# A change to a kernel

A Trainium2 kernel in raw Bass. Each change is traced through the code before it is run; then its result is given, and at the end why.

## The inputs

From the reference program:

~~~python
D_MODEL = 1024
BATCH = 1
SEQ = 512
DEPTH = 1
POOL_WINDOWS = (2, 4, 8, 16)
POOL_GROUPS = len(POOL_WINDOWS)
POOL_WIDTH = D_MODEL
POOL_GROUP = POOL_WIDTH // POOL_GROUPS
SGU_CHUNK = 128
SGU_WIDTH = D_MODEL
SGU_HEADS = 8
SGU_HEAD_DIM = SGU_WIDTH // SGU_HEADS
N_BRANCHES = 2
IN_WIDTH = POOL_WIDTH + 2 * SGU_WIDTH + N_BRANCHES * D_MODEL
D_FF = 2816
CONV_WIDTH = 3
PLE_DIM = 256
EPS = 1e-6
DEPTH_2 = 2
N_MIXERS = 2
A_HEADS = 16
A_KV_HEADS = 2
A_HEAD_DIM = 64
WINDOW = 128
BLOCK = 128
NUM_BUCKETS = 32
MAX_DISTANCE = 128
B_HEADS = 16
Q_LORA = 256
KV_LORA = 128
QK_NOPE = 64
QK_ROPE = 32
V_DIM = 64
ROPE_BASE = 10000.0
NEG = -1e30
N_A_LAYERS = (DEPTH_2 + 1) // 2
N_B_LAYERS = DEPTH_2 // 2
A_IN_COLS = (A_HEADS + 2 * A_KV_HEADS) * A_HEAD_DIM
B_IN_COLS = Q_LORA + KV_LORA + QK_ROPE
_drawn_inputs = setup_inputs
def setup_inputs(seed=0):
    out = dict(first_inputs(seed))
    for name, value in second_inputs(seed + 1).items():
        if name != "x":
            out[name + "_2"] = value
    return out
def setup_inputs(seed=0):
    import zlib
    import numpy as np
    out = dict(_drawn_inputs(seed))
    spreads = {}
    factors = {'sgu_norm': 8.0,
     'b_spatial': 3.188,
     'conv_b': 3.411,
     'ple_norm': 6.614,
     'a_q_gain_2': 6.822,
     'a_k_gain_2': 6.367,
     'a_sinks_2': 3.137,
     'b_q_norm_2': 8.0,
     'b_kv_norm_2': 5.158,
     'b_q_gain_2': 8.0,
     'b_k_gain_2': 7.998}
    for name, (base, spread) in spreads.items():
        noise = np.random.default_rng([zlib.crc32(name.encode()), seed]).standard_normal(out[name].shape)
        drawn = base * np.exp(spread * noise) if base else spread * noise
        out[name] = __import__('jax').numpy.asarray(drawn.astype(out[name].dtype))
    for name, factor in factors.items():
        out[name] = (out[name] * factor).astype(out[name].dtype)
    return out
~~~

## The kernel

This version passes the check below. Parts that the changes do not touch are left out, as marked.

~~~python
import math
from contextlib import ExitStack
import numpy as np
import concourse.bass as bass
from concourse import mybir
F32 = mybir.dt.float32
F32R = mybir.dt.float32r
BF16 = mybir.dt.bfloat16
I32 = mybir.dt.int32
ALU = mybir.AluOpType
ACT = mybir.ActivationFunctionType
AX = mybir.AxisListType
T, D, DFF = 512, 1024, 2816
# ... lines 14 to 27 left out
    def at(self, name):
        if name in self.events:
            return self.events[name]
        assert not self.final, name
        return None, 0
# ... lines 33 to 38 left out
    def __init__(self, table, engine, sem, step=1):
        self.table, self.engine, self.sem, self.step, self.n = table, engine, sem, step, 0
    def up(self, *names, free=None):
        self.n += self.step
        event = (self.sem, self.n)
        if not self.table.final:
            for name in names:
                assert name not in self.table.events, name
                self.table.events[name] = event
            for name in free if isinstance(free, list) else [free] if free else []:
                self.table.vacant.setdefault(name, []).append(event)
        self.table.latest[self.engine] = event
        return self.sem, self.step
# ... lines 52 to 54 left out
    def wait_ge(self, sem, value):
        if value and self.known.get(sem.name, 0) < value:
            self.known[sem.name] = value
            self.e.wait_ge(sem, value)
# ... lines 59 to 63 left out
class Ring:
    def __init__(self, slots, home, before):
        self.slots, self.home, self.before = list(slots), home, before
# ... lines 67 to 73 left out
    def part(self, k):
        other = Ring(self.slots[-k:], self.home, self.before)
        other.holder = self.holder[-k:]
# ... lines 77 to 142 left out
def order(tiles):
    steps, home, before = [], {}, {}
# ... lines 145 to 178 left out
    def dense(names, n, K, src, vi=0, base=0, kw=0, scaled=False, wide=False, ring=None, frees=None):
# ... lines 180 to 191 left out
    def scale(names):
# ... lines 193 to 536 left out
def out_partial(name, src, bases, keys, ring, next_tile, norm_step, add_x, do, after=None, sums=None, late=8):
    units = [(j, c) for j in range(4) for c in range(8)]
    held = {}
    def run(n):
        for j, c in units[:n]:
            base = bases[j % len(bases)]
            if c == 0:
                held[j] = next_tile(name, j, 1)
            b = ring.take((name, j, c))
            do("dense", b, held[j], 0, 2, src, keys(), base, c, None)
            norm_step()
            add_x(c, b, 1.0)
            for x in [c - 1] * (j == 3 and c > 0) + [c] * (j == 3 and c == 7):
                if after:
                    after(x)
                if x < late:
                    sums(x)
            if c == 7:
                do("used", held[j])
        del units[:n]
# ... lines 557 to 584 left out
        for hp in range(2):
# ... lines 586 to 737 left out
        for part in range(3) if i < 16 else ():
# ... lines 739 to 783 left out
def build(nc, a, out, ctx):
# ... lines 785 to 788 left out
    at, maybe = table.at, table.maybe
    def signal(engine, name, step=1):
# ... lines 791 to 793 left out
    steps, home, before = order(tiles)
    X = sb("X", [128, 8, T])
    Hh, Hl = sb("Hh", [128, 8, T], F32R), sb("Hl", [128, 8, T], F32R)
    Ph, Pl = sb("Ph", [128, 16, T], F32R), sb("Pl", [128, 16, T], F32R)
# ... lines 798 to 819 left out
    gq_a, gk_a, gq_b, gk_b = sm[:, 5:6], sm[:, 6:7], sm[:, 7:8], sm[:, 8:9]
# ... lines 821 to 832 left out
    w_hi, pair_hi, act_out = signal("act", "s_w_hi"), signal("act", "s_pair_hi"), signal("act", "s_act_out")
    w_lo, pair_lo, dve_out = signal("dve", "s_w_lo"), signal("dve", "s_pair_lo"), signal("dve", "s_dve_out")
    x_new = signal("dve", "s_x_new")
    w_lo_pool, pool_out = signal("pool", "s_w_lo_pool"), signal("pool", "s_pool_out")
    landed = {n: signal("dma", "d_" + n, 16) for n in (
        "x0", "x1", "par", "sm", "pos", "pos2", "rb", "ws", "p", "fill", "bw", "out", "bias0", "bias1", "raw0", "raw1")}
    def f(ap):
        return ap.bitcast(F32)
    def bank(name):
        return BANK[home[name]][:, :]
# ... lines 843 to 872 left out
    vh, vl = (W[:, 0:8, :].rearrange("p a b -> p (a b)").rearrange("p (n d) -> p n d", n=4) for W in (Ph, Pl))
# ... lines 874 to 883 left out
    own_rows = pki[:, 304:308].bitcast(F32)
    qt = mflat(0, 2).rearrange("p (n d) -> p n d", n=4)
    QB = [qt[:, n, :] for n in range(4)] + [mflat(2, 8)[:, 2688:2944]]
    SS = [mflat(2, 8)[:, 896 * i:896 * i + 896] for i in range(3)]
    kd = mflat(6, 8).rearrange("p (n g u d) -> p n g u d", n=4, g=2, u=2)
    BR = [Z[:, 1024 * i:1024 * i + 896] for i in range(2)]
    SEG = [(0, 128), (128, 384), (384, 640), (640, 896)]
    TURNED = [((0, 0), (0, 1), (1, 1), (1, 2)), ((2, 2), (2, 3), (3, 3))]
# ... lines 892 to 898 stand in the diff
    ssq, rq, rms = small[:, 16:32], small[:, 32:48], small[:, 64:80]
    def pflat(W, a, b):
        return W[:, :, :].rearrange("p a b -> p (a b)")[:, a:b]
    kr = krt[:, :].rearrange("p (n d) -> p n d", n=4)
    krot, kr_t0, kr_t1 = (pki[:, 128 * i:128 * i + 128].bitcast(F32).rearrange("p (n d) -> p n d", n=4) for i in range(3))
    v_scale, v_shift, y_scale = pkf[:, 0:16], pkf[:, 16:32], pkf[:, 32:48]
    lat, lat2, rs4sq = pkf[:, 48:56], pkf[:, 56:64], pkf[:, 64:68]
    fac = [pkf[:, 112 + 16 * x:128 + 16 * x] for x in range(2)]
    ss, ny_v, ny_y = ([pkf[:, z + 16 * x:z + 16 + 16 * x] for x in range(2)] for z in (144, 208, 240))
# ... lines 908 to 911 left out
    PT = [[[pflat(W, 1536 + 1280 * y + z0, 1536 + 1280 * y + z1) for W in (Ph, Pl)]
           for z0, z1 in ((0, 512), (512, 1024), (1024, 1280))] for y in range(2)]
    vB = [[pflat(W, 4096 + 768 * x, 4864 + 768 * x).rearrange("p (n w) -> p n w", n=4) for W in (Ph, Pl)]
          for x in range(4)]
    OB = [(Hh[:, c, :], Hl[:, c, :]) for c in range(4)] + [(Ph[:, q, :], Pl[:, q, :]) for q in (14, 15, 0, 1)]
# ... lines 917 to 926 left out
    def weights(n, vi):
        o, k, w, _ = tiles[n][2][vi]
        return tuple(W[:, n % 3, o:o + k * w].rearrange("p (k w) -> p k w", k=k) for W in (Wh, Wl))
# ... lines 930 to 934 left out
    def act_pair(src):
        return (Ph, Pl) if src == "P" else (Hh, Hl)
    def pe_program(pe):
        mm, turn = pe.e.matmul, pe.e.transpose
        def mm3(o, lh, ll, rh, rl, start, stop):
            mm(o, ll, rh, start=start, stop=False)
            mm(o, lh, rl, start=False, stop=False)
            return mm(o, lh, rh, start=False, stop=stop)
# ... lines 943 to 946 left out
        def four(o, src, part=128):
# ... lines 948 to 950 left out
        def project(o, W, c0, w, blocks, stride, K, src, keys):
            for q, b in enumerate(blocks):
                for k in range(K):
                    pe.wait_ge(*at(keys[k]))
                    last = mm3(o[:, stride * q:stride * q + w], src[0][:, k, 128 * b:128 * b + 128],
                               src[1][:, k, 128 * b:128 * b + 128], W[0][:, k, c0:c0 + w], W[1][:, k, c0:c0 + w],
                               k == 0, k == K - 1)
            return last
        for kind, *s in steps:
# ... lines 960 to 965 left out
            elif kind == "params":
# ... lines 967 to 969 left out
                for i, n in enumerate((99, 88, 88)):
# ... lines 971 to 985 left out
            elif kind == "dense":
                b, n, vi, K, src, keys, base, c, frees = s
# ... lines 988 to 991 left out
                cc = slice(128 * c, 128 * c + 128)
                for k in range(K):
                    pe.wait_ge(*at(keys[base + k]))
                    ins = mm3(o, wh[:, k, cc], wl[:, k, cc], xh[:, base + k, :], xl[:, base + k, :], k == 0, k == K - 1)
                    if frees:
                        ins.then_inc(*bank_full.up(("h_read", frees, k), *([b] if k == K - 1 else [])))
                if not frees:
                    ins.then_inc(*bank_full.up(b))
            elif kind == "dense_wide":
                names, n, vi, K, src, keys, base, c0 = s
# ... lines 1002 to 1004 left out
                for k0, k1 in ((0, K - 2), (K - 2, K)):
                    for c, b in enumerate(names):
                        o = vacant(b)
                        cc = slice(128 * (c0 + c), 128 * (c0 + c) + 128)
                        for k in range(k0, k1):
                            pe.wait_ge(*at(keys[base + k]))
                            ins = mm3(o, wh[:, k, cc], wl[:, k, cc], xh[:, base + k, :], xl[:, base + k, :], k == 0,
                                      k == K - 1)
                        if k1 == K:
                            ins.then_inc(*bank_full.up(b))
            elif kind == "dense_wpool":
# ... lines 1016 to 1019 left out
                for k in (2 * g, 2 * g + 1):
                    pe.wait_ge(*at(keys[k]))
                    ins = mm3(o, wh[:, k, 128 * c:128 * c + 128], wl[:, k, 128 * c:128 * c + 128], Ph[:, k, :],
                              Pl[:, k, :], k == 2 * g, k == 2 * g + 1)
                ins.then_inc(*bank_full.up(b))
            elif kind in ("norm_cols", "norm_rows"):
# ... lines 1026 to 1028 left out
                for n in range(4):
                    ins = mm(o[:, n:n + 1], SQ[:, 128 * n:128 * n + 128], ones[:, 0:1], start=True, stop=True)
                ins.then_inc(*bank_full.up(("b_cols", nv)))
            elif kind == "norm2_cols":
# ... lines 1033 to 1036 left out
                for i, q in enumerate((SQ, SQ2)):
                    for n in range(4):
                        ins = mm(o[:, 4 * i + n:4 * i + n + 1], q[:, 128 * n:128 * n + 128], ones[:, 0:1], start=True,
                                 stop=True)
                ins.then_inc(*bank_full.up(("b_cols", nv)))
            elif kind == "norm_spread":
# ... lines 1043 to 1045 left out
                mm(o, ones[:, :], tmp(("t_diag", nv)), start=True, stop=True).then_inc(
                    *bank_full.up(("b_spread", nv), free=("t_diag", nv)))
            elif kind == "norm2_x":
# ... lines 1049 to 1051 left out
                mm(o, ones[:, :], tmp(("t_diag1", nv)), start=True, stop=True).then_inc(
# ... lines 1053 to 1066 left out
            elif kind == "mix":
# ... lines 1068 to 1071 left out
                for q in range(4):
                    sl, hc = slice(128 * q, 128 * q + 128), slice(128 * h, 128 * h + 128)
                    ins = mm3(o[:, sl], vh[:, q, hc], vl[:, q, hc], WS[:, 0, sl], WS[:, 1, sl], True, True)
# ... lines 1075 to 1080 left out
            elif kind == "bias_sum":
# ... lines 1082 to 1085 left out
                for half in range(2):
                    q0 = 64 * half + 16 * v
                    for j in range(3):
                        ins = mm(o, steps_h[:, j, 64 - 64 * half:192 - 64 * half],
# ... lines 1090 to 1092 left out
            elif kind == "out_tile":
                i, v0, v1 = s
                for c, ver in enumerate((v0, v1)):
# ... lines 1096 to 1109 left out
            elif kind == "a_k_turn":
                g, = s
                pe.wait_ge(*at("a_kd"))
                o = vacant(("a_kt", g))
                four(o, lambda n: kd[:, n, g, :, :].rearrange("p u d -> p (u d)")).then_inc(*bank_full.up(("a_kt", g)))
            elif kind == "a_q_turn":
                g, hp = s
                pe.wait_ge(*at(("a_qn", g)))
                o = vacant(("a_qt", g, hp))
# ... lines 1119 to 1127 stand in the diff
                    o = vacant(("a_s", h, m))
# ... lines 1129 to 1135 stand in the diff
                S = SS[h % 3]
                pe.wait_ge(*at(("a_scaled", h)))
                o = vacant(("a_t", h, m))
                for i, (j, n) in enumerate(TURNED[m]):
                    z = SEG[n][0] + 128 * (j - max(n - 1, 0))
                    ins = turn(o[:, 128 * i:128 * i + 128], S[:, z:z + 128], ident[:, :])
                ins.then_inc(*bank_full.up(("a_t", h, m)))
            elif kind == "a_values":
# ... lines 1144 to 1149 left out
                pe.wait_ge(*at("a_pad"))
                half = slice(0, 128) if odd else slice(64, 192)
                for j in (0, 2, 1, 3):
                    _, m, z, w, q0 = SPAN[j]
                    ins = mm3(o[:, q0:q0 + w], vP[0][:, j, kv, half], vP[1][:, j, kv, half], Ph[:, slot + m, z:z + w],
                              Pl[:, slot + m, z:z + w], not odd and j == 0, bool(odd and j == 3))
                ins.then_inc(*bank_full.up(("a_v", h)))
            elif kind == "b_latent":
# ... lines 1158 to 1161 left out
                cc = slice(0, 128) if i == 2 else slice(128 * i, 128 * i + 128)
                for k in range(8):
                    pe.wait_ge(*at(keys[k]))
                    ins = mm3(o, wh[:, k, cc], wl[:, k, cc], Hh[:, k, :], Hl[:, k, :], k == 0, k == 7)
                ins.then_inc(*bank_full.up(("b_c", i)))
            elif kind == "b_kr":
# ... lines 1168 to 1170 left out
                for k in range(8):
                    pe.wait_ge(*at(keys[k]))
                    ins = mm3(o[0:32, :], wh[:, k, 128:160], wl[:, k, 128:160], Hh[:, k, :], Hl[:, k, :], k == 0, k == 7)
                ins.then_inc(*bank_full.up(("b_kr",)))
            elif kind == "b_sumsq":
# ... lines 1176 to 1180 left out
                for n in range(4):
                    for i in rows:
                        ins = mm(o[:, n:n + 1], tmp(("t_bc", i))[:, 128 * n:128 * n + 128], ones[:, 0:1],
# ... lines 1184 to 1191 left out
            elif kind == "b_unit":
# ... lines 1193 to 1196 left out
                if u < 2:
                    ins = project(o, weights(n, 0), 192 * x, 192, (2 * half, 2 * half + 1), 256, 2, (Ph, Pl),
                                  [("b_cT", 0), ("b_cT", 1)])
                else:
                    ins = project(o, weights(n, 1), 256 * x, 256, (2 * half, 2 * half + 1), 256, 1,
                                  (Ph[:, 2:3, :], Pl[:, 2:3, :]), [("b_cT", 2)])
# ... lines 1203 to 1210 left out
            elif kind == "b_scores":
                h, part = s
                (qh, ql), (kh, kl) = QK[h % 2]
# ... lines 1214 to 1216 left out
                for n, z in PARTS_B[part]:
                    L, qs = 128 * (n + 1), slice(128 * n, 128 * n + 128)
                    mm(o[:, z:z + L], ql[0:96, qs], kh[0:96, 0:L], start=True, stop=False)
                    mm(o[:, z:z + L], qh[0:96, qs], kl[0:96, 0:L], start=False, stop=False)
                    ins = mm(o[:, z:z + L], qh[0:96, qs], kh[0:96, 0:L], start=False, stop=True)
                ins.then_inc(*bank_full.up(("b_s", h, part)))
            elif kind == "b_turns":
# ... lines 1224 to 1227 left out
                for i, (j, n) in enumerate(TURNED_B[part]):
                    ins = turn(o[:, 128 * i:128 * i + 128], E[n][:, 128 * j:128 * j + 128], ident[:, :])
                ins.then_inc(*bank_full.up(("b_t", h, part), free=[("t_e", 2), ("t_e", 3)] if (h, part) == (14, 2) else ()))
            elif kind == "b_values":
# ... lines 1232 to 1240 left out
                half = slice(64, 192) if odd else slice(0, 128)
                for j in (0, 1, 2, 3):
                    part, z, w = SPAN_B[j]
                    ph, pl = (t[:, z:z + w] for t in PT[h % 2][part])
                    ins = mm3(o[:, 512 - w:512], vh_[:, j, half], vl_[:, j, half], ph, pl, not odd and j == 0,
                              bool(odd and j == 3))
                ins.then_inc(*bank_full.up(("b_v", h)))
            elif kind == "b_out":
# ... lines 1249 to 1252 left out
                cc = slice(128 * (c % 4), 128 * (c % 4) + 128)
                for k in range(4):
                    pe.wait_ge(*at(("hb", 4 * i + k)))
                    oh, ol = OB[4 * i + k]
                    ins = mm3(o, wh[:, k, cc], wl[:, k, cc], oh, ol, k == 0, k == 3)
                ins.then_inc(*bank_full.up(b))
    def act_program(act):
        run = act.e.activation
# ... lines 1261 to 1267 left out
        for kind, *s in steps:
            if kind == "mark":
                table.alias((s[0], "act"), "act")
            elif kind == "split":
                n, _ = s
                for i, (x, y) in enumerate(halves(n)):
# ... lines 1274 to 1276 left out
                    run(Wh[:, n % 3, x:y], RAW[:, n % 2, x:y], ACT.Copy).then_inc(*w_hi.up(("w_hi", n, i)))
# ... lines 1278 to 1287 left out
            elif kind == "x_in":
                c, = s
                if c % 2:
                    act.wait_ge(*at(("b_xin", c)))
                    run(X[:, c, :], bank(("b_xin", c)), ACT.Copy).then_inc(*act_out.up(("x", 0, c), free=("b_xin", c)))
            elif kind == "h_pair":
# ... lines 1294 to 1296 left out
                act.wait_ge(*maybe(("h_read", ver, c) if ver == "s0" else ("h_read", ver)))
                if gname is None:
                    act.wait_ge(*at("gains2"))
                run(Hh[:, c, :], X[:, c, :], ACT.Copy, scale=gain_of(gname, c, base)).then_inc(
# ... lines 1301 to 1310 left out
            elif kind == "stats2":
                c, xver = s
                act.wait_ge(*at(("x", xver, c)))
                if c == 0:
                    all_gone("sgu_done")
                    act.wait_ge(*at("pk"))
                    run(SQ2, X[:, c, :], ACT.Square, scale=gain("final_norm", c)).then_inc(
                        *act_out.up(("sq2", 0), ("x_sq2", xver, c)))
                else:
                    run(vacant(("t_sq2", c)), X[:, c, :], ACT.Square, scale=gain("final_norm", c)).then_inc(
                        *act_out.up(("sq2_in", c), ("x_sq2", xver, c)))
            elif kind == "norm_spread":
# ... lines 1323 to 1327 left out
                run(RVIEW[R], bank(("b_spread", nv)), ACT.Copy).then_inc(
                    *act_out.up(("R", nv), free=("b_spread", nv)))
            elif kind == "pool":
# ... lines 1331 to 1333 left out
                run(z0, bank(("pool", g, c)), ACT.Copy).then_inc(*act_out.up(("pool_in", g, c), free=("pool", g, c)))
# ... lines 1335 to 1337 left out
                run(Ph[:, q, :], src, ACT.Copy).then_inc(*pair_hi.up(("p_hi", q, s[2])))
            elif kind == "pool_scale":
                b, q, ver = s
                act.wait_ge(*at(b))
                run(Ph[:, q, :], bank(b), ACT.Copy, scale=gain("pool_scale", q - 8)).then_inc(
                    *pair_hi.up(("p_hi", q, ver)))
            elif kind == "pair":
# ... lines 1345 to 1348 left out
                run(Ph[:, q, :], tmp(name) if src == "tmp" else bank(name), ACT.Copy).then_inc(
                    *pair_hi.up(("p_hi", q, ver)))
# ... lines 1351 to 1354 left out
            elif kind == "v":
# ... lines 1356 to 1359 left out
                for q in range(2):
                    ins = run(vv[:, 256 * q:256 * q + 256], o[:, 256 * q:256 * q + 256], ACT.Gelu,
                              scale=rs4[:, 2 * half + q:2 * half + q + 1])
# ... lines 1363 to 1365 left out
                run(vh[:, 2 * half:2 * half + 2, 256 * i:256 * i + 256], vv.rearrange("p (q d) -> p q d", q=2),
                    ACT.Copy).then_inc(*pair_hi.up(("v_hi", i, half)))
# ... lines 1368 to 1372 left out
            elif kind == "ws_pair":
# ... lines 1374 to 1377 left out
                run(WS[:, 0, :], tmp(("t_ws", h)), ACT.Copy).then_inc(*pair_hi.up(("ws_hi", h)))
            elif kind == "mix":
# ... lines 1380 to 1382 left out
                run(Ph[:, 8 + h, :], tmp(("t_mix", h)), ACT.Copy).then_inc(*pair_hi.up(("p_hi", 8 + h, ver)))
# ... lines 1384 to 1387 left out
            elif kind == "branch_b":
# ... lines 1389 to 1391 left out
                run(Ph[:, c, :], M[:, c, :], ACT.Copy).then_inc(*pair_hi.up(("p_hi", c, ver)))
            elif kind == "bias_sum":
# ... lines 1394 to 1399 left out
                run(Z[:, 512 * v:512 * v + 512], bank(b), ACT.Copy).then_inc(*act_out.up(("bias_part", ch, v), free=b))
# ... lines 1401 to 1404 left out
            elif kind == "conv":
                b, t, cc = s
                act.wait_ge(*at(("scaled", b)))
                run(vacant(t), bank(b), ACT.Identity, bias=convp(-1, cc), scale=convp(2, cc)).then_inc(
# ... lines 1409 to 1413 left out
            elif kind == "ple":
# ... lines 1415 to 1418 left out
                run(M[:, c, :], bank(("ple", c)), ACT.Copy).then_inc(*act_out.up(("ple_m", c), free=("ple", c)))
# ... lines 1420 to 1423 left out
            elif kind == "out_tile":
# ... lines 1425 to 1427 left out
                run(out_m(i)[:, :, 128:256], bank(("b_out", i, 1)).rearrange("p (n d) -> p n d", n=4), ACT.Copy).then_inc(
# ... lines 1429 to 1436 left out
            elif kind == "a_kv":
# ... lines 1438 to 1443 left out
                for q in range(2):
                    ins = run(sq[:, q], bv[:, q, 0:2, :], ACT.Square, scale=rs4[:, 2 * half + q:2 * half + q + 1])
                ins.then_inc(*act_out.up(("a_ksq", half)))
                for q in range(2):
                    n = 2 * half + q
                    ins = run(vP[0][:, n, :, 64:128], bv[:, q, 2:4, :], ACT.Copy, scale=rs4[:, n:n + 1])
                ins.then_inc(*pair_hi.up(("a_v_hi", half)))
                if half:
                    run(sm[:, 13:14], mhalf, ACT.Exp)
            elif kind == "a_q_out":
# ... lines 1454 to 1457 left out
                run(sq, o, ACT.Square, scale=rs4[:, b:b + 1]).then_inc(*act_out.up(("a_qsq", g, b)))
                u = 4 * g + b
                if u == 4:
                    act.wait_ge(*at(("a_kt", 1)))
                if u > 4:
                    act.wait_ge(*at(("a_qt", (u - 5) // 4, 1)))
                run(QB[u % 5], o, ACT.Copy, scale=rs4[:, b:b + 1]).then_inc(
                    *act_out.up(("a_q", g, b), free=("aq", g, b)))
            elif kind == "a_k_turn":
                g, = s
                act.wait_ge(*at(("a_kt", g)))
                run(Ph[:, g, :], bank(("a_kt", g)), ACT.Copy, scale=gk_a).then_inc(*pair_hi.up(("a_kT_hi", g)))
            elif kind == "a_q_turn":
# ... lines 1471 to 1479 stand in the diff
                nm, sums_, es = (sm[:, 160 + x + 4 * i:164 + x + 4 * i] for i in (1, 2, 3))
                for n, (z0, z1) in enumerate(SEG):
                    if n % 2 == 0:
                        act.wait_ge(*at(("a_biased", h, n // 2)))
                    run(S[:, z0:z1], S[:, z0:z1], ACT.Exp, bias=nm[:, n:n + 1], scale=-1.0, accum_out=sums_[:, n:n + 1])
                run(es, nm, ACT.Exp, bias=sinkc[:, h:h + 1]).then_inc(*act_out.up(("a_exp", h)))
            elif kind == "a_pt":
                h, m, q, _ = s
# ... lines 1488 to 1491 left out
                run(Ph[:, q, 0:w], bank(("a_t", h, m))[:, 0:w], ACT.Copy).then_inc(*pair_hi.up(("a_pt_hi", h, m)))
            elif kind == "b_begin":
                all_gone(("norm", "b"))
            elif kind == "b_latent":
# ... lines 1496 to 1499 left out
                run(Ph[:, i, :], bank(("b_c", i)), ACT.Copy, scale=g).then_inc(*pair_hi.up(("b_cT_hi", i)))
                run(sq, bank(("b_c", i)), ACT.Square).then_inc(*act_out.up(("b_csq", i)))
            elif kind == "b_kr":
                t = vacant(("t_kr",))
                act.wait_ge(*at(("b_kr",)))
                run(t[0:32, :], bank(("b_kr",))[0:32, :], ACT.Copy).then_inc(*act_out.up("b_kr_raw", free=("b_kr",)))
                run(sm[:, 13:14], mhalf, ACT.Exp)
            elif kind == "b_kr_turn":
                act.wait_ge(*at(("b_krt",)))
                act.wait_ge(*at(("rs4", "b")))
                for n in range(4):
                    ins = run(kr[:, n, :], bank(("b_krt",))[:, 32 * n:32 * n + 32], ACT.Copy, scale=rs4[:, n:n + 1])
                ins.then_inc(*act_out.up("b_krn", free=("b_krt",)))
            elif kind == "b_unit":
                g, u, _ = s
                x, half = g % 2, u % 2
                tb = slice(2 * half, 2 * half + 2)
                o, t = bank(("b_u", g, u)), vacant(("t_bu", g, u))
                act.wait_ge(*at(("b_u", g, u)))
                if u < 2:
# ... lines 1520 to 1524 left out
                    run(qts[x][:, tb, :, :].rearrange("p n h d -> p n (h d)"), src, ACT.Copy).then_inc(
                        *act_out.up(("b_uqk", g, u), free=("b_u", g, u)))
                else:
# ... lines 1528 to 1532 left out
                    run(kts[x][:, tb, :, 0:64], b4[:, :, :, 0:64], ACT.Copy).then_inc(*act_out.up(("b_uqk", g, u)))
# ... lines 1534 to 1536 left out
                    for q in range(2):
                        n = 2 * half + q
                        dst = vB[g % 4][0][:, n, :].rearrange("p (h d) -> p h d", d=64)[:, 0:3:2, :]
                        ins = run(dst, b4[:, q, :, 64:128], ACT.Copy, scale=lat[:, 4 + n:5 + n])
                    ins.then_inc(*pair_hi.up(("b_v_hi", g, u)))
            elif kind == "b_qk":
# ... lines 1543 to 1548 left out
                run(QK[h % 2][e][0][0:96, :], bank((name, h))[0:96, :], ACT.Copy, scale=g[0:96, :]).then_inc(
                    *pair_hi.up((name + "_hi", h)))
            elif kind == "b_exp":
# ... lines 1552 to 1555 left out
                for part in (1, 2) if late else (0,):
                    act.wait_ge(*at(("b_max", h, part)))
                    for n, z in PARTS_B[part]:
                        ins = run(E[n], E[n], ACT.Exp, bias=nmax[h % 2][:, n:n + 1], scale=-1.0,
                                  accum_out=sums[:, y + n:y + n + 1])
                    ins.then_inc(*act_out.up(("b_exp", h, part)))
            elif kind == "b_pt_hi":
# ... lines 1563 to 1567 left out
                run(PT[h % 2][part][0], bank(("b_t", h, part))[:, 0:w], ACT.Copy).then_inc(
                    *pair_hi.up(("b_pT_hi", h, part)))
            elif kind == "b_attended":
                c, = s
                act.wait_ge(*at(("b_v", 2 * c + 1)))
                run(OB[c][0], bank(("b_o", c)), ACT.Copy).then_inc(*pair_hi.up(("hb_hi", c)))
    def dve_program(dve):
        tt, ts, stt, copy, reduce = (dve.e.tensor_tensor, dve.e.tensor_scalar, dve.e.scalar_tensor_tensor,
# ... lines 1576 to 1584 left out
        def rsqrt(dst, src, n, name, free=None):
# ... lines 1586 to 1591 left out
        def root(dst, name):
# ... lines 1593 to 1599 left out
            for i in range(3):
# ... lines 1601 to 1603 left out
                stt(u, u, -0.5, v, ALU.mult, ALU.mult).then_inc(*dve_out.up((name, i, "vy2")))
                dve.wait_ge(*at((name, i, "vy2")))
                stt(dst, u, 1.5, dst, ALU.add, ALU.mult).then_inc(*dve_out.up(name if i == 2 else (name, i + 1)))
# ... lines 1607 to 1611 left out
        def low_of(name, q, ver, src, hi, free):
            dve.wait_ge(*at(hi))
            tt(Pl[:, q, :], src, f(Ph[:, q, :]), ALU.subtract).then_inc(*pair_lo.up(("p", q, ver), free=free))
        for kind, *s in steps:
            if kind == "mark":
                table.alias((s[0], "dve"), "dve")
            elif kind == "split":
                n, low = s
                if low == "dve":
                    for i, (x, y) in enumerate(halves(n)):
# ... lines 1622 to 1624 left out
                        tt(Wl[:, n % 3, x:y], RAW[:, n % 2, x:y], f(Wh[:, n % 3, x:y]), ALU.subtract).then_inc(
# ... lines 1626 to 1637 left out
            elif kind == "h_pair":
                ver, c, xver, gname, base = s
                dve.wait_ge(*at(("h_hi", ver, c)))
                stt(Hl[:, c, :], X[:, c, :], gain_of(gname, c, base), f(Hh[:, c, :]), ALU.mult, ALU.subtract).then_inc(
# ... lines 1642 to 1660 left out
            elif kind == "norm2_cols":
# ... lines 1662 to 1671 left out
                stt(v2, v1, EPS, v2, ALU.mult, ALU.add).then_inc(*dve_out.up(("r12", "mean")))
# ... lines 1673 to 1689 left out
            elif kind == "pool":
# ... lines 1691 to 1703 left out
                stt(src[:, 16:16 + w], src[:, 16:16 + w], float(w), rinv[:, 0:w], ALU.mult, ALU.mult).then_inc(
                    *dve_out.up(("pool_head", g, c)))
                dve.wait_ge(*at(("pool_head", g, c)))
                stt(src[:, 16:528], src[:, 16:528], 1.0 / w, z[0][:, 16:528], ALU.mult, ALU.subtract).then_inc(
                    *dve_out.up(("pool_mean", g, c)))
                low_of("p", q, ver, src[:, 16:528], ("p_hi", q, ver), [("t_pool", g, c, i) for i in range(3)])
            elif kind == "pool_scale":
                b, q, ver = s
                dve.wait_ge(*at(("p_hi", q, ver)))
                stt(Pl[:, q, :], bank(b), gain("pool_scale", q - 8), f(Ph[:, q, :]), ALU.mult, ALU.subtract).then_inc(
# ... lines 1714 to 1731 left out
            elif kind == "v":
# ... lines 1733 to 1735 left out
                tt(ll, tmp(("t_v", i, half)).rearrange("p (q d) -> p q d", q=2), f(hh), ALU.subtract).then_inc(
# ... lines 1737 to 1747 left out
            elif kind == "ws_pair":
# ... lines 1749 to 1756 left out
                tt(WS[:, 1, :], t, f(WS[:, 0, :]), ALU.subtract).then_inc(*pair_lo.up(("ws", h), free=("t_ws", h)))
# ... lines 1758 to 1776 left out
            elif kind == "bias_table":
# ... lines 1778 to 1786 left out
                tt(d, rb2[:, 0:16], rb2[:, 16:32], ALU.subtract).then_inc(*dve_out.up(("drb_rest", 0)))
                dve.wait_ge(*at("own_rows"))
                for j in range(3):
# ... lines 1790 to 1797 left out
                    if j < 2:
                        tt(d, d, step_of, ALU.subtract).then_inc(*dve_out.up(("drb_rest", j + 1)))
            elif kind == "bias_compare":
# ... lines 1801 to 1807 left out
                stt(Gv, keys, lo, pkf[:, 256:384].unsqueeze(2).broadcast_to([128, 128, GU]), ALU.add,
# ... lines 1809 to 1816 left out
            elif kind == "conv":
# ... lines 1818 to 1820 left out
                stt(v[:, 1:T], o[:, 0:T - 1], convp(1, cc), v[:, 1:T], ALU.mult, ALU.add).then_inc(
                    *dve_out.up(("conv1", t)))
                dve.wait_ge(*at(("conv1", t)))
                stt(v[:, 2:T], o[:, 0:T - 2], convp(0, cc), v[:, 2:T], ALU.mult, ALU.add).then_inc(
# ... lines 1825 to 1830 left out
            elif kind == "add_x":
# ... lines 1832 to 1836 left out
                stt(X[:, c, :], bank(b), factor, X[:, c, :], ALU.mult, ALU.add).then_inc(*x_new.up(("x", ver, c), free=b))
# ... lines 1838 to 1857 left out
            elif kind == "trig":
# ... lines 1859 to 1866 left out
                all_gone(("norm", "s1"))
# ... lines 1868 to 1879 left out
                stt(r, kk, -c1, ang, ALU.mult, ALU.add).then_inc(*dve_out.up("rest1"))
                dve.wait_ge(*at("rest1"))
                stt(r, kk, -c2, r, ALU.mult, ALU.add).then_inc(*dve_out.up("rest2"))
                dve.wait_ge(*at("rest2"))
                stt(r, kk, -c3, r, ALU.mult, ALU.add).then_inc(*dve_out.up("rest3"))
# ... lines 1885 to 1892 left out
            elif kind == "tables":
# ... lines 1894 to 1896 left out
                for e, row in enumerate((grow_q, grow_k)):
# ... lines 1898 to 1902 left out
                    stt(sg[:, :, 0:16], sn4, -1.0, g2.broadcast_to([128, 4, 16]), ALU.mult, ALU.mult)
# ... lines 1904 to 1909 left out
            elif kind == "a_kv":
# ... lines 1911 to 1917 left out
                for q in range(2):
                    n = 2 * half + q
                    ins = stt(vP[1][:, n, :, 64:128], bv[:, q, 2:4, :], rs4[:, n:n + 1], f(vP[0][:, n, :, 64:128]),
                              ALU.mult, ALU.subtract)
                ins.then_inc(*pair_lo.up(("a_v_lo", half)))
# ... lines 1923 to 1945 left out
                for b0, b1 in ((0, 4),) if g == 0 else ((0, g - 1), (g - 1, g), (g, 4)):
                    if b0 == b1:
                        continue
                    first = (4 * g + b0) % 5
                    qv = QB[4] if first == 4 else qt[:, first:first + b1 - b0, :].rearrange("p n d -> p (n d)")
                    qv = qv.rearrange("p (m d) -> p m d", d=64)
                    ins = tt(qv, qv, rq[:, 4 * b0:4 * b1].unsqueeze(2).broadcast_to([128, 4 * (b1 - b0), 64]), ALU.mult)
                ins.then_inc(*dve_out.up(("a_qn", g)))
# ... lines 1954 to 1968 stand in the diff
                nm = sm[:, 164 + x:168 + x]
                dve.wait_ge(*at("a_sinks"))
                for m in range(2):
                    o = bank(("a_s", h, m))
                    dve.wait_ge(*at(("a_s", h, m)))
                    dve.wait_ge(*at(("bias", h)))
                    if h > 1:
                        dve.wait_ge(*at(("a_t", h - 3, 1) if h > 2 else ("a_kt", 1)))
# ... lines 1977 to 1981 left out
                    ins.then_inc(*dve_out.up(("a_biased", h, m), free=("a_s", h, m)))
# ... lines 1983 to 1990 left out
            elif kind == "a_pt":
# ... lines 1992 to 1994 left out
                tt(Pl[:, q, 0:w], bank(("a_t", h, m))[:, 0:w], f(Ph[:, q, 0:w]), ALU.subtract).then_inc(
                    *pair_lo.up(("p", q, ver), free=("a_t", h, m)))
            elif kind == "b_begin":
                all_gone(("norm", "b"))
            elif kind == "b_latent":
# ... lines 2000 to 2003 left out
                stt(Pl[:, i, :], bank(("b_c", i)), g, f(Ph[:, i, :]), ALU.mult, ALU.subtract).then_inc(
                    *pair_lo.up(("b_cT", i), free=("b_c", i)))
# ... lines 2006 to 2020 left out
            elif kind == "b_factors":
                e, = s
                cols, both = slice(4 * e, 4 * e + 4), slice(8 * e, 8 * e + 8)
# ... lines 2024 to 2048 left out
            elif kind == "b_unit":
# ... lines 2050 to 2058 left out
                if u > 1:
                    b4 = bank(("b_u", g, u)).rearrange("p (n h d) -> p n h d", n=2, h=2)
                    dve.wait_ge(*at(("b_v_hi", g, u)))
                    for q in range(2):
                        n = 2 * half + q
                        hi, lo_ = (W[:, n, :].rearrange("p (h d) -> p h d", d=64)[:, 0:3:2, :] for W in vB[g % 4])
                        ins = stt(lo_, b4[:, q, :, 64:128], lat[:, 4 + n:5 + n], f(hi), ALU.mult, ALU.subtract)
                    ins.then_inc(*pair_lo.up(("b_v_lo", g, u), free=("b_u", g, u)))
            elif kind == "b_qk":
# ... lines 2068 to 2071 left out
                stt(lo_[0:96, :], bank((name, h))[0:96, :], g[0:96, :], f(hi[0:96, :]), ALU.mult, ALU.subtract).then_inc(
                    *pair_lo.up((done, h), free=(name, h)))
# ... lines 2074 to 2091 left out
            elif kind == "b_pt_lo":
# ... lines 2093 to 2096 left out
                tt(lo_, bank(("b_t", h, part))[:, 0:w], f(hi), ALU.subtract).then_inc(
                    *pair_lo.up(("b_pT", h, part), free=("b_t", h, part)))
# ... lines 2099 to 2103 left out
            elif kind == "b_attended":
                c, = s
                dve.wait_ge(*at(("hb_hi", c)))
                tt(OB[c][1], bank(("b_o", c)), f(OB[c][0]), ALU.subtract).then_inc(
                    *pair_lo.up(("hb", c), free=("b_o", c)))
    def pool_program(pool):
        memset, select, tt = pool.e.memset, pool.e.affine_select, pool.e.tensor_tensor
        for kind, *s in steps:
            if kind == "mark":
                table.alias((s[0], "pool"), "pool")
            elif kind == "consts":
                memset(ident[:, :], 0.0).then_inc(*pool_out.up("ident0"))
# ... lines 2116 to 2123 left out
                select(out=ident[:, :], in_=ident[:, :], compare_op=ALU.not_equal, fill=1.0, base=0, pattern=[[-1, 128]],
                       channel_multiplier=1).then_inc(*pool_out.up("ident"))
                memset(maskb[:, :], 0.0).then_inc(*pool_out.up("maskb0"))
# ... lines 2127 to 2132 left out
                memset(TMP[:, :, 0:16], 0.0).then_inc(*pool_out.up("const"))
            elif kind == "split":
                n, low = s
                if low == "pool":
                    for i, (x, y) in enumerate(halves(n)):
# ... lines 2138 to 2140 left out
                        tt(Wl[:, n % 3, x:y], RAW[:, n % 2, x:y], f(Wh[:, n % 3, x:y]), ALU.subtract).then_inc(
                            *w_lo_pool.up(*([("w_lo", n)] if i else [])))
            elif kind == "stats":
                nv, c, _ = s
                if c and nv != "mix":
                    pool.wait_ge(*at(("sq_in", nv, c)))
                    pool.wait_ge(*at(("sq", nv, c - 1)))
                    tt(SQ, SQ, tmp(("t_sq", nv, c)), ALU.add).then_inc(
                        *pool_out.up(("sq", nv, c), free=("t_sq", nv, c)))
            elif kind == "stats2":
                c, _ = s
                if c:
                    pool.wait_ge(*at(("sq2_in", c)))
                    pool.wait_ge(*at(("sq2", c - 1)))
                    tt(SQ2, SQ2, tmp(("t_sq2", c)), ALU.add).then_inc(*pool_out.up(("sq2", c), free=("t_sq2", c)))
            elif kind == "v_norm":
                pool.wait_ge(*at("ws_landed"))
                select(out=wsp, in_=wsp, compare_op=ALU.is_ge, fill=0.0, base=0, pattern=[[0, 8], [-1, 128]],
                       channel_multiplier=1).then_inc(*pool_out.up("ws_masked"))
            elif kind == "bias_consts":
                for event in gone("sgu_done"):
                    pool.wait_ge(*event)
                rows_ = Z[:, 0:128].rearrange("p (n k) -> p n k", n=4)
                for k in range(32):
                    ins = memset(rows_[:, :, k:k + 1], BND[k])
                ins.then_inc(*pool_out.up("bounds"))
                memset(rb2[:, 16:32], 0.0).then_inc(*pool_out.up("rb_zero"))
# ... lines 2168 to 2173 stand in the diff
                ins.then_inc(*pool_out.up("a_pad"))
            elif kind == "a_q_norm":
                g, = s
                pool.wait_ge(*at(("a_qss", g, 3)))
                if g:
                    pool.wait_ge(*at(("a_rq", g - 1)))
                tt(rms, ssq, eps64.broadcast_to([128, 16]), ALU.add).then_inc(*pool_out.up(("a_qss_in", g)))
                pool.wait_ge(*at(("a_qss_in", g)))
                if g:
                    pool.wait_ge(*at(("a_qn", g - 1)))
                tt(rq, rms, mhalf.broadcast_to([128, 16]), ALU.pow).then_inc(*pool_out.up(("a_rq", g)))
            elif kind == "a_norm":
# ... lines 2186 to 2191 left out
                tt(v, v, rs[:, 1:4].unsqueeze(2).broadcast_to([128, 3, 256]), ALU.mult).then_inc(
                    *pool_out.up(("a_scaled", h)))
            elif kind == "b_begin":
                for event in gone(("norm", "b")):
                    pool.wait_ge(*event)
                for x in range(4):
                    for W in vB[x]:
                        ins = memset(f(W[:, :, 64:128]), 0.0)
                ins.then_inc(*pool_out.up("b_pad"))
            elif kind == "b_rotate":
# ... lines 2202 to 2213 left out
                tt(t2, q[:, :, :, 64:80], s_[:, :, :, 16:32], ALU.mult).then_inc(
                    *pool_out.up(("b_rot_products", g)))
                pool.wait_ge(*at(("b_rot_products", g)))
                tt(q[:, :, :, 64:80], t0[:, :, :, 0:16], t1, ALU.add)
                tt(q[:, :, :, 80:96], t0[:, :, :, 16:32], t2, ALU.add).then_inc(*pool_out.up(("b_rot", g)))
            elif kind == "b_norm":
# ... lines 2220 to 2231 left out
                tt(v, ss[g % 2][:, c0:c1], v_scale[:, c0:c1], ALU.mult).then_inc(*pool_out.up(("b_y", g, c0, "scaled")))
                pool.wait_ge(*at(("b_y", g, c0, "scaled")))
                tt(v, v, v_shift[:, c0:c1], ALU.add).then_inc(*pool_out.up(("b_y", g, c0, "mean")))
                pool.wait_ge(*at(("b_y", g, c0, "mean")))
                tt(y, v, mhalf.broadcast_to([128, c1 - c0]), ALU.pow).then_inc(*pool_out.up(("b_y", g, c0)))
                pool.wait_ge(*at(("b_y", g, c0)))
                tt(fac[g % 2][:, c0:c1], y, y_scale[:, c0:c1], ALU.mult).then_inc(
                    *pool_out.up(*([("b_Fk", g)] if c1 == 16 else []), *([("b_F", g)] if c0 == 0 else [])))
            elif kind == "b_scale":
# ... lines 2241 to 2252 left out
                tt(kf[:, :, 0:64], kf[:, :, 0:64], fk.unsqueeze(2).broadcast_to([128, 8, 64]), ALU.mult).then_inc(
                    *pool_out.up(("b_ks", g)))
            elif kind == "b_sum":
# ... lines 2256 to 2260 left out
                ins.then_inc(*pool_out.up(("b_scaled", h)))
    def out_m(i):
        return M[:, 2 * i:2 * i + 2, :].rearrange("p a b -> p (a b)").rearrange("p (n d) -> p n d", n=4)
    def sp_program(sp):
        dma = sp.e.dma_start
        pos = flat(a["positions_2"])
        for kind, *s in steps:
            if kind == "load":
# ... lines 2269 to 2272 left out
                for i, (o, k, w, src) in enumerate(parts):
# ... lines 2274 to 2276 left out
            elif kind == "x_load":
                half, = s
                sl = slice(512 * half, 512 * half + 512)
# ... lines 2280 to 2282 left out
            elif kind == "small_loads":
# ... lines 2284 to 2290 left out
                for name, d in (("a_q_gain_2", gq_a), ("a_k_gain_2", gk_a)):
# ... lines 2292 to 2294 left out
                for i, (name, d, row) in enumerate((("b_q_gain_2", gq_b, grow_q), ("b_k_gain_2", gk_b, grow_k))):
# ... lines 2296 to 2355 left out
    for one in programs:
# ... lines 2357 to 2361 left out
    for one, engine in zip(programs, (nc.tensor, nc.scalar, nc.vector, nc.gpsimd, nc.sync)):
# ... lines 2363 to 2384 left out
~~~

## The check

Each version is built for the chip and then run in the instruction-level simulator with its race detector on. The run must end, and the outputs must be finite and agree with the reference within bounds. A version can fail by a data race, a semaphore race, a deadlock, NaN or inf, wrong values, a read of memory that it has not written, or a refusal by the build. The simulator fills memory that was never written with NaN and refuses most reads of bytes that still belong to an earlier tile.

## Change 1, to the kernel above

~~~diff
--- before.py
+++ after.py
@@ -892,7 +892,8 @@
     SPAN = [(0, 0, 0, 256, 0), (1, 0, 256, 256, 128), (2, 1, 0, 256, 256), (3, 1, 256, 128, 384)]
     vP = [W[:, 13:16, :].rearrange("p a b -> p (a b)").rearrange("p (n g w) -> p n g w", n=4, g=2) for W in (Ph, Pl)]
     QT = [(Ph[:, 3, :], Pl[:, 3, :]), (WS[:, 0, :], WS[:, 1, :]), (Ph[:, 12, :], Pl[:, 12, :]),
-          (Ph[:, 2, :], Pl[:, 2, :])]
+          ]
+    KB = (Ph[:, 2, :], Pl[:, 2, :])
     nsink = small[:, 48:64]
     ssk, rk = small[:, 0:8], small[:, 8:16]
     rk4 = rk.rearrange("p (n g) -> p n g", n=4)
@@ -1119,9 +1120,8 @@
                 four(o, lambda n: QB[(4 * g + n) % 5][:, 128 * hp:128 * hp + 128]).then_inc(*bank_full.up(("a_qt", g, hp)))
             elif kind == "a_scores":
                 h, = s
-                part = slice(64 * (h % 2), 64 * (h % 2) + 64)
-                qh, ql = QT[h // 2 % 4]
-                kh, kl = Ph[:, h // 8, :], Pl[:, h // 8, :]
+                q = QT[h // 2 % 3][h % 2]
+                kh, kl = Ph[:, h // 8, :], KB[h // 8] if h % 2 else Pl[:, h // 8, :]
                 pe.wait_ge(*at(("a_qT", h // 2)))
                 pe.wait_ge(*at(("a_kT", h // 8)))
                 for m in range(2):
@@ -1129,7 +1129,8 @@
                     for n in (2 * m, 2 * m + 1):
                         qs, ks = slice(128 * n, 128 * n + 128), slice(128 * max(n - 1, 0), 128 * (n + 1))
                         s0, s1 = (z - SEG[2 * m][0] for z in SEG[n])
-                        ins = mm3(o[:, s0:s1], qh[part, qs], ql[part, qs], kh[part, ks], kl[part, ks], True, True)
+                        mm(o[:, s0:s1], q[:, qs], kl[:, ks], start=True, stop=False)
+                        ins = mm(o[:, s0:s1], q[:, qs], kh[:, ks], start=False, stop=True)
                     ins.then_inc(*bank_full.up(("a_s", h, m)))
             elif kind == "a_turns":
                 h, m = s
@@ -1471,9 +1472,11 @@
                 g, hp = s
                 c = 2 * g + hp
                 act.wait_ge(*at(("a_qt", g, hp)))
-                if c > 3:
-                    act.wait_ge(*at(("a_s", 2 * c - 7, 1)))
-                run(QT[c % 4][0], bank(("a_qt", g, hp)), ACT.Copy, scale=gq_a).then_inc(*pair_hi.up(("a_qT_hi", c)))
+                if c > 2:
+                    act.wait_ge(*at(("a_s", 2 * c - 5, 1)))
+                for x, part in enumerate((slice(0, 64), slice(64, 128))):
+                    ins = run(QT[c % 3][x][part, :], bank(("a_qt", g, hp))[part, :], ACT.Copy, scale=gq_a[part, :])
+                ins.then_inc(*pair_hi.up(("a_qT_hi", c)))
             elif kind == "a_exp":
                 h, = s
                 S, x = SS[h % 3], 16 * (h % 4)
@@ -1954,15 +1957,20 @@
             elif kind == "a_k_turn":
                 g, = s
                 dve.wait_ge(*at(("a_kT_hi", g)))
-                stt(Pl[:, g, :], bank(("a_kt", g)), gk_a, f(Ph[:, g, :]), ALU.mult, ALU.subtract).then_inc(
-                    *pair_lo.up(("a_kT", g), free=("a_kt", g)))
+                dve.wait_ge(*at("a_zero"))
+                for W, part in ((Pl[:, g, :], slice(0, 64)), (KB[g], slice(64, 128))):
+                    ins = stt(W[part, :], bank(("a_kt", g))[part, :], gk_a[part, :], f(Ph[part, g, :]), ALU.mult,
+                              ALU.subtract)
+                ins.then_inc(*pair_lo.up(("a_kT", g), free=("a_kt", g)))
             elif kind == "a_q_turn":
                 g, hp = s
                 c = 2 * g + hp
-                qh, ql = QT[c % 4]
+                low, high = slice(0, 64), slice(64, 128)
                 dve.wait_ge(*at(("a_qT_hi", c)))
-                stt(ql, bank(("a_qt", g, hp)), gq_a, f(qh), ALU.mult, ALU.subtract).then_inc(
-                    *pair_lo.up(("a_qT", c), free=("a_qt", g, hp)))
+                for q, part, other in zip(QT[c % 3], (low, high), (high, low)):
+                    ins = stt(q[other, :], bank(("a_qt", g, hp))[part, :], gq_a[part, :], f(q[part, :]), ALU.mult,
+                              ALU.subtract)
+                ins.then_inc(*pair_lo.up(("a_qT", c), free=("a_qt", g, hp)))
             elif kind == "a_soft":
                 h, = s
                 S, B, x = SS[h % 3], BR[h % 2], 16 * (h % 4)
@@ -2168,6 +2176,8 @@
             elif kind == "a_begin":
                 for event in gone(("norm", "a")):
                     pool.wait_ge(*event)
+                memset(f(Pl[:, 0:3, :]), 0.0)
+                memset(f(KB[0]), 0.0).then_inc(*pool_out.up("a_zero"))
                 for W in vP:
                     memset(f(W[:, :, :, 0:64]), 0.0)
                     ins = memset(f(W[:, :, :, 128:192]), 0.0)
~~~

### Trace

1. The hunks, in diff order.
- Views: `QT` drops from four entries to three (Ph/Pl 3, WS 0/1, Ph/Pl 12). `KB = (Ph[:, 2, :], Pl[:, 2, :])` takes over the old fourth entry.
- PE `a_scores`: `q = QT[h // 2 % 3][h % 2]`. The key low part is `KB[h // 8]` for odd h and `Pl[:, h // 8, :]` for even h. Two full 128-row matmuls replace three 64-row ones.
- ACT `a_q_turn`: the reuse wait becomes `c > 2`, `("a_s", 2 * c - 5, 1)`. Two half-partition copies are made, and the second one signals.
- DVE `a_k_turn`: new wait on `a_zero`, then two half writes into Pl[:, g] and KB[g].
- DVE `a_q_turn`: two half writes whose output half is the opposite of the input half.
- Pool `a_begin`: two memsets, Pl 0:3 and Ph 2. The second one signals `a_zero`.

2. Does the new product equal the old one? `a_k_turn` on PE transposes `kd[:, n, g, :, :]` with `u d` flattened. `kd` has u=2, and the old code used either half of this transpose as the same key, so rows 0–63 and 64–127 both hold k.
- For h=0: q is Ph 3. ACT writes rows 0–63 with q_hi. DVE takes the zip entry (low, high), reads bank rows 0–63 minus `f(q[0:64])`, and writes rows 64–127 with q_lo. Against kh this gives q_hi·k_hi + q_lo·k_hi. Against Pl[:, 0] it needs rows 0–63 = k_lo and rows 64–127 = 0, which gives q_hi·k_lo.
- For h=1: q is Pl 3, with rows 64–127 = q_hi and rows 0–63 = q_lo. KB[0] needs rows 64–127 = k_lo and rows 0–63 = 0.
These are the same three terms as `mm3`, in two matmuls.

3. Does the conditional expression bind as intended? `Ph[:, h // 8, :], KB[h // 8] if h % 2 else Pl[:, h // 8, :]` is a pair whose second element is the conditional. For h=9 it gives (Ph 1, Pl 2), and for h=8 it gives (Ph 1, Pl 1). Both are right.

4. Who writes the zero halves? `memset(f(Pl[:, 0:3, :]), 0.0)` covers Pl 0, Pl 1 and Pl 2, and Pl 2 is KB[1]. `memset(f(KB[0]), 0.0)` covers Ph 2. The zeros needed are Pl 0 and Pl 1 rows 64–127, Ph 2 rows 0–63 and Pl 2 rows 0–63. All are covered.
For g=0 DVE writes Pl 0 rows 0–63 and Ph 2 rows 64–127. For g=1 it writes Pl 1 rows 0–63 and Pl 2 rows 64–127. No zeroed half is overwritten, and no k_lo half is missed.

5. Can the memset land after the DVE data? `dve.wait_ge(*at("a_zero"))` stands before both `stt` writes. The first memset carries no increment. The Trainium skill's GPSIMD page says each core starts instruction N+1 only after finishing its own share of N, and that completion needs all eight cores. The second memset's increment therefore follows every core's share of the first. The vP memsets that follow touch slots 13–15 only.
PE waits for `("a_kT", h // 8)`, which DVE raises on the second `stt`, after its waits on `a_kT_hi` and `a_zero`. The zeros reach PE through that chain.

6. Could the memset hit slots still being read? It follows `for event in gone(("norm", "a")): pool.wait_ge(*event)`, the same guard as the vP memsets. The body of `gone` and the placement of the mark are left out. Two facts support it: ACT already wrote Ph 0 and Ph 1 in `a_k_turn` with only the transpose wait printed, and the norm's X depends on earlier P products. No printed line has a reader of Pl 0:3 or Ph 2 between the mark and the key turn. The views of `steps_h` are left out, so this closes only on the printed lines.

7. Is slot 2 used by something else during attention? The old QT[3] was (Ph 2, Pl 2), holding c=3 (heads 6, 7) and c=7 (heads 14, 15). The old c=3 write had no reader wait, and the old c=7 write waited only for `("a_s", 7, 1)`. No other user could have sat there from c=3 through head 15. KB[0] is read until head 7 and KB[1] until head 15, which ends no later than before. This does not settle the interval before c=3.

8. Is the three-deep reuse wait right?
- c=0, 1, 2 fill slots 0, 1, 2 with no wait.
- c=3 reuses slot 0 from heads 0 and 1: 2·3−5 = 1, `("a_s", 1, 1)`, the last read of head 1.
- c=5 reuses slot 2 from c=2 (heads 4, 5): wait 5.
- c=7 reuses slot 1 from c=4 (heads 8, 9): wait 9.
All are exact. DVE writes the other halves only after `("a_qT_hi", c)`, which ACT raises after that wait, so those are ordered behind PE too.
Slot 0 (Ph/Pl 3) now serves c=6, heads 12 and 13; before, its last use was c=4, heads 8 and 9. Whether attended or P^T slots enter 3 after head 9 depends on lines left out. Old QT held 3, 12 and 2 in rotation, and no printed line of this attention hands 3 to another use.

9. Can the tighter wait close a cycle? ACT at c=3 now needs scores of head 1, where it needed nothing. DVE at c=3 waits for ACT, and DVE frees score banks through `("a_biased", h, m)`. If the step list put turn c=3 before the scores of head 1, PE could still issue them only with vacant banks. The order of these steps is in lines left out.
The old constraints were c=4 after head 1, c=5 after head 3 and c=7 after head 7. The new ones are c=4 after head 3, c=5 after head 5 and c=7 after head 9. Group g's turns feed heads 4g to 4g+3, so c=3 is needed only from head 6, c=5 from head 10 and c=7 from head 14. A valid order has ample room, but it cannot be confirmed. No cycle follows from the printed lines.

10. Are the operands legal? The DVE turn reads PSUM rows 0–63, SBUF `f(q[0:64])` and `gq_a[0:64]`, and writes SBUF rows 64–127. The Trainium skill's Vector page restricts the quadrants of two SBUF inputs, and here tensor and pointer scalar start in the same quadrant (0 and 0, or 64 and 64). It tracks the output's start quadrant separately from the inputs'. There is one PSUM input. ACT stays on one half.
PE now has K=128, N at most 256, all in one bank. Each n region closes its start/stop group before the next opens, so bits cleared by the next start hurt nothing.

11. Does the bank free too early? `free=("a_qt", g, hp)` and `free=("a_kt", g)` ride on the second `stt`, and the queue is strict FIFO. ACT's reads precede `a_qT_hi`. Both readers are finished when the bank frees.

12. Weighing. Values, zeros, ring distances and operand starts agree. The riskiest new access is PE's full-height read of Pl[:, g] and KB[g], whose untouched halves must be zero; `dve.wait_ge(*at("a_zero"))` closes it. The remaining doubt is a deadlock from the earlier reuse wait at c=3, followed by an unseen tenant of slot 3. Neither is shown by a printed line, so the forecast is a pass.

Verdict before the run: it passes the check (chance of passing: 75 in 100).

### Result

The version passed the check. It also gave the right result on a Trainium2 chip.

## Why change 1 passed

A near version failed with a data race:

~~~text
RaceCondition: Serialization hazard (Pool instruction with Q7 core 0 writing SBUF partitions 64-79 then Pool instruction with Q7 core 4 writing SBUF partitions 64-79): the earlier instruction is Pool instruction #131 and engine Pool is only synchronized with Pool instructions through #130 when the current instruction issues; two Q7 cores both reading, or both writing, the same 16 SBUF partitions at the same time can corrupt data and hang the Pool engine (seen on trn2 hardware). Make the Pool engine wait for the earlier instruction's completion before it issues the current one.
Earlier instruction:
[cut]
~~~

From that version to this one:

~~~diff
--- before.py
+++ after.py
@@ -1125,5 +1125,4 @@
                 pe.wait_ge(*at(("a_qT", h // 2)))
                 pe.wait_ge(*at(("a_kT", h // 8)))
-                pe.wait_ge(*at("a_pad"))
                 for m in range(2):
                     o = vacant(("a_s", h, m))
@@ -1959,4 +1958,5 @@
                 g, = s
                 dve.wait_ge(*at(("a_kT_hi", g)))
+                dve.wait_ge(*at("a_zero"))
                 for W, part in ((Pl[:, g, :], slice(0, 64)), (KB[g], slice(64, 128))):
                     ins = stt(W[part, :], bank(("a_kt", g))[part, :], gk_a[part, :], f(Ph[part, g, :]), ALU.mult,
@@ -2177,7 +2177,6 @@
                 for event in gone(("norm", "a")):
                     pool.wait_ge(*event)
-                memset(f(Pl[64:128, 0:2, :]), 0.0)
-                for K in KB:
-                    memset(f(K[0:64, :]), 0.0)
+                memset(f(Pl[:, 0:3, :]), 0.0)
+                memset(f(KB[0]), 0.0).then_inc(*pool_out.up("a_zero"))
                 for W in vP:
                     memset(f(W[:, :, :, 0:64]), 0.0)
~~~

The easiest place to break it is the zeroing on Pool, because two of the four 64-row halves that need zeros do not start where the neighbouring full-height memsets start. The near version wrote `memset(f(Pl[64:128, 0:2, :]), 0.0)`. Counted from start partition 64, core 0 serves 64-79. The `K[0:64, :]` memsets use cores 0 to 3 on 0-63. The full-height `memset(f(W[:, :, :, 0:64]), 0.0)` puts core 4 on 64-79. Nothing made Pool wait between them.

The message says the same: core 0, then core 4, both writing 64-79, with Pool synchronized only through #130 when #131 is the earlier instruction. The pair is likely the `Pl[64:128, ...]` memset and the first vP memset.

The line that keeps this version right is `memset(f(Pl[:, 0:3, :]), 0.0)`, together with `f(KB[0])`. Both start at partition 0 and span all rows, so each core keeps its own 16 partitions through the vP memsets. The rule comes from the message and the settled core map. The GPSIMD page supports it: consecutive Pool instructions are no barrier between cores.

The full height also clears the halves that later hold k_lo, so the memsets must be ordered before the `stt` writes.

The trace in hindsight. The forecast was right. Steps 4 and 5 decided it: the halves that need zeros are covered, and the memsets are ordered before the k_lo writes. Step 5 used each core's own share of consecutive memsets but did not compare their start partitions, the point on which the near version failed. Step 12 named the `a_zero` wait, not the risk that the run shows.

Steps 6, 8 and 9 rested on left-out lines: the `gone` guard, later tenants of slot 3 and the step order. The simulator pass settles these doubts for the simulated program: no race, no deadlock. The right result on the chip shows no harm in that run. The half-to-half writes of step 10 were accepted in both.

To carry over. When a change adds Pool memsets on part of the partitions, count the Q7 cores from each operand's start partition and compare with neighbouring Pool instructions that touch the same partitions, even in other columns. If full height is used instead, check that a wait orders it before data written to the cleared halves.
